# A change to a kernel

A Trainium2 kernel in Tile. Each change is traced through the code before it is run; then its result is given, and at the end why.

## The inputs

From the reference program:

~~~python
D_MODEL = 1024
BATCH = 1
SEQ = 256
DEPTH = 2
D_FF = 2816
A_CHUNK = 128
A_GROUPS = 4
A_GROUP_DIM = 128
A_WIDTH = A_GROUPS * A_GROUP_DIM
B_WINDOW = 128
B_Q_HEADS = 8
B_KV_HEADS = 2
B_HEAD_DIM = 64
B_Q_PER_KV = B_Q_HEADS // B_KV_HEADS
B_WIDTH = B_Q_HEADS * B_HEAD_DIM
B_KV_WIDTH = B_KV_HEADS * B_HEAD_DIM
C_CHUNK = 128
C_HEADS = 4
C_QK_DIM = 128
C_V_DIM = 256
C_QK_WIDTH = C_HEADS * C_QK_DIM
C_V_WIDTH = C_HEADS * C_V_DIM
SPLIT_SIZES = (A_WIDTH, A_WIDTH,
               B_WIDTH, B_KV_WIDTH, B_KV_WIDTH,
               C_QK_WIDTH, C_QK_WIDTH, C_V_WIDTH, C_V_WIDTH,
               3 * D_MODEL)
IN_WIDTH = sum(SPLIT_SIZES)
NORM_EPS = 1e-6
GN_EPS = 1e-5
kernel_name = "hybrid_gmlp_swa_retention_macaron"
_first_inputs = setup_inputs
_narrow_inputs = setup_inputs
~~~

The reference program's inputs, by name, type and shape:

~~~text
x: float32 [1, 256, 1024]
ffn1_norm: float32 [2, 1024]
ffn1_w_in: float32 [2, 1024, 5632]
ffn1_w_out: float32 [2, 2816, 1024]
mix_norm: float32 [2, 1024]
w_in: float32 [2, 1024, 7936]
b_gate: float32 [2, 3072]
gmlp_v_norm: float32 [2, 512]
gmlp_w_s: float32 [2, 4, 128, 128]
gmlp_b_s: float32 [2, 4, 128]
attn_sinks: float32 [2, 8]
ret_gn: float32 [2, 1024]
w_branch_a: float32 [2, 512, 1024]
w_branch_b: float32 [2, 512, 1024]
w_branch_c: float32 [2, 1024, 1024]
w_out: float32 [2, 1024, 1024]
ffn2_norm: float32 [2, 1024]
ffn2_w_in: float32 [2, 1024, 5632]
ffn2_w_out: float32 [2, 2816, 1024]
final_norm: float32 [1024]
~~~

## The kernel

This version passes the check below.

~~~python
from contextlib import ExitStack
import numpy as np
import concourse.bass as bass
import concourse.tile as tile
from concourse import mybir
from concourse._compat import with_exitstack
F32 = mybir.dt.float32
F32R = mybir.dt.float32r
AF = mybir.ActivationFunctionType
ALU = mybir.AluOpType
AX = mybir.AxisListType
P = 128
D = 1024
T = 256
L = 2
DFF = 2816
KD = D // P
KF = DFF // P
NORM_EPS = 1e-6
GN_EPS = 1e-5
A_U, A_V, B_Q, B_K, B_V = 0, 512, 1024, 1536, 1664
C_Q, C_K, C_V, C_G, GATE = 1792, 2304, 2816, 3840, 4864
UNIT = 1024
CHUNK = 2
WAIT = 1
STEPS = 1
NEG = -1.0e30
V_N1, V_NM, V_N2, V_BG, V_GN, V_LEN = 0, 8, 16, 24, 48, 56
K_DIST, K_DEC, K_QW, K_KW, K_LEN = 0, 256, 768, 1280, 1284
LAST = [(0, 512), (512, 256), (768, 256)]
@with_exitstack
def trunk(ctx: ExitStack, tc: tile.TileContext, xt, wst, vecs, rows, fin, wsp, consts, out):
    nc = tc.nc
    n_units = wst.shape[0] * CHUNK
    cp = ctx.enter_context(tc.tile_pool(name="cp", bufs=1))
    xp = ctx.enter_context(tc.tile_pool(name="xp", bufs=1))
    rawp = ctx.enter_context(tc.tile_pool(name="rawp", bufs=3))
    wp = ctx.enter_context(tc.tile_pool(name="wp", bufs=4))
    big = ctx.enter_context(tc.tile_pool(name="big", bufs=9))
    low = ctx.enter_context(tc.tile_pool(name="low", bufs=5))
    tmp = ctx.enter_context(tc.tile_pool(name="tmp", bufs=2))
    sml = ctx.enter_context(tc.tile_pool(name="sml", bufs=4))
    psa = ctx.enter_context(tc.tile_pool(name="psa", bufs=3, space=bass.MemoryType.PSUM))
    psb = ctx.enter_context(tc.tile_pool(name="psb", bufs=2, space=bass.MemoryType.PSUM))
    def t8(name, shape=(P, 8, T), dt=F32):
        return big.tile(list(shape), dt, tag="t8", name=name)
    def t4(name, shape, dt=F32):
        return low.tile(list(shape), dt, tag="t4", name=name)
    def halves(name, src):
        t = t4(name, (P, 2, 512), F32R)
        nc.scalar.copy(t[:, 0], src)
        nc.vector.tensor_tensor(t[:, 1], src, t[:, 0].bitcast(F32), ALU.subtract)
        return t
    def mm3(o, a, b, start, stop):
        mm(o, a[0], b[0], start, False)
        mm(o, a[0], b[1], False, False)
        mm(o, a[1], b[0], False, stop)
    def tm(name, shape=(P, 2, T), dt=F32):
        return tmp.tile(list(shape), dt, tag="tm", name=name)
    def ps(name, shape=(P, 512)):
        return psb.tile(list(shape), F32, tag="ps", name=name)
    class Split:
        def __init__(self, name, n, pool=None):
            if pool is None:
                self.tiles = [t8(f"{name}{i}", (P, 4, 2, T), F32R) for i in range((n + 3) // 4)]
                self.per = 4
            else:
                self.tiles = [pool.tile([P, n, 2, T], F32R, tag="xs", name=name)]
                self.per = n
        def both(self, k):
            return self.tiles[k // self.per][:, k % self.per]
        def part(self, k, i, n=1):
            k0 = k % self.per
            t = self.tiles[k // self.per]
            return t[:, k0, i, :] if n == 1 else t[:, k0 : k0 + n, i, :]
        def put(self, k, n, src):
            hi = self.part(k, 0, n)
            nc.scalar.copy(hi, src)
            nc.vector.tensor_tensor(self.part(k, 1, n), src, hi.bitcast(F32), ALU.subtract)
    side = []
    def start(gen):
        side.append(gen)
    def tick():
        left = STEPS
        for g in list(side):
            try:
                if next(g) is not WAIT:
                    left -= 1
                    if left == 0:
                        return
            except StopIteration:
                side.remove(g)
    def finish(gen):
        if gen in side:
            side.remove(gen)
            for _ in gen:
                pass
    state = {"unit": 0, "raw": None, "at": UNIT, "hi": None, "lo": None}
    def unit():
        u = state["unit"]
        if u:
            tick()
        state["unit"] += 1
        pieces = 2 if u == 0 else 1
        if u % CHUNK == 0 and u:
            raw = rawp.tile([P, CHUNK, UNIT], F32, tag="raw", name=f"raw{u}")
            nc.sync.dma_start(raw, wst[u // CHUNK].rearrange("p (a b) -> p a b", a=CHUNK))
            state["raw"] = raw
        src = state["raw"][:, u % CHUNK, :]
        hi = wp.tile([P, UNIT], F32R, tag="hi", name=f"whi{u}")
        lo = wp.tile([P, UNIT], F32R, tag="lo", name=f"wlo{u}")
        w = UNIT // pieces
        for i in range(pieces):
            sl = slice(i * w, (i + 1) * w)
            nc.scalar.copy(hi[:, sl], src[:, sl])
            nc.vector.tensor_tensor(lo[:, sl], src[:, sl], hi[:, sl].bitcast(F32), ALU.subtract)
            if u == 0:
                take_first(i)
        state.update(hi=hi, lo=lo, at=0)
    def weights(width):
        if state["at"] == UNIT:
            unit()
        a = state["at"]
        state["at"] = a + width
        return state["hi"][:, a : a + width], state["lo"][:, a : a + width]
    def mm(o, a, b, start, stop):
        nc.tensor.matmul(o, a, b, start=start, stop=stop, skip_group_check=True)
    def feat(name, nk, xs, paired=True):
        ac = psa.tile([P, 2, 2, T], F32, tag="acc", name=name)
        for k in range(nk):
            hi, lo = weights(2 * P)
            for c in range(2):
                if paired:
                    mm(ac[:, c], hi[:, c * P : (c + 1) * P], xs.both(k), k == 0, False)
                else:
                    for i in range(2):
                        mm(ac[:, c, 0, :], hi[:, c * P : (c + 1) * P], xs.part(k, i), k == 0 and i == 0, False)
                mm(ac[:, c, 0, :], lo[:, c * P : (c + 1) * P], xs.part(k, 0), False, k == nk - 1)
        return ac
    def join(out_ap, ac):
        nc.scalar.copy(out_ap, ac[:, :, 1, :])
        nc.vector.tensor_tensor(out_ap, ac[:, :, 0, :], out_ap, ALU.add)
    def toks(name, nk, xs, width, apart=0):
        if apart:
            ac = [ps(f"{name}{s}") for s in range(2)]
        else:
            t = psa.tile([P, 2, 512], F32, tag="acc", name=name)
            ac = [t[:, s] for s in range(2)]
        def add(k, s, hi, lo):
            a, b = [xs.part(k, i)[:, s * P : (s + 1) * P] for i in range(2)]
            o = ac[s][:, 0:width]
            mm(o, a, hi, k == 0, False)
            mm(o, b, hi, False, False)
            mm(o, a, lo, False, k == nk - 1)
        for k in range(nk - apart):
            w = weights(width)
            for s in range(2):
                add(k, s, *w)
        ends = [(k, weights(width)) for k in range(nk - apart, nk)]
        for s in range(2):
            for k, w in ends:
                add(k, s, *w)
        return ac
    vec = cp.tile([P, L * V_LEN], F32, name="vec")
    nc.scalar.dma_start(vec, vecs)
    xT = xp.tile([P, KD, T], F32, name="xT")
    raw = rawp.tile([P, CHUNK, UNIT], F32, tag="raw", name="raw0")
    state["raw"] = raw
    for x0, x1, w0, w1 in ((0, 2, 0, 512), (2, 4, 512, 1024), (4, 8, 1024, 2048)):
        nc.sync.dma_start(xT[:, x0:x1, :], xt[:, x0:x1, :])
        nc.sync.dma_start(raw.rearrange("p a b -> p (a b)")[:, w0:w1], wst[0][:, w0:w1])
    con = cp.tile([P, K_LEN], F32, name="con")
    ones = cp.tile([P, 1], F32, name="ones")
    nc.vector.memset(ones, 1.0)
    nhalf = cp.tile([P, 2], F32, name="nhalf")
    nc.vector.memset(nhalf, -0.5)
    ident = cp.tile([P, P], F32, name="ident")
    nc.gpsimd.memset(ident, 1.0)
    nc.gpsimd.affine_select(
        ident, ident, pattern=[[-1, P]], compare_op=ALU.is_equal, fill=0.0, base=0, channel_multiplier=1
    )
    keys = cp.tile([P, 2, 2, T], F32R, name="keys")
    vals = cp.tile([P, 2, 2, 2, P], F32R, name="vals")
    zero = tm("zero", (P, 512))
    nc.gpsimd.memset(zero, 0.0)
    for i in range(2):
        nc.vector.tensor_copy(keys[:, i].rearrange("p a b -> p (a b)"), zero)
        nc.vector.tensor_copy(vals[:, i].rearrange("p a b c -> p (a b c)"), zero)
    def vcol(l, at, c):
        i = l * V_LEN + at + c
        return vec[:, i : i + 1]
    class Norm:
        def __init__(self, l, at, name):
            self.l, self.at, self.name = l, at, name
            self.xs = Split(f"xs{name}", KD, xp)
            self.sq = sml.tile([P, 2, T], F32, tag="sq", bufs=1, name=f"sq{name}")
            self.rb = self.rt = None
        def take(self, c):
            g = vcol(self.l, self.at, c)
            hi = self.xs.part(c, 0)
            nc.scalar.activation(hi, xT[:, c, :], AF.Copy, scale=g)
            nc.vector.scalar_tensor_tensor(
                self.xs.part(c, 1), xT[:, c, :], g, hi.bitcast(F32), ALU.mult, ALU.subtract
            )
        def square(self, c):
            xv = xT[:, c : c + 2, :]
            if c == 0:
                nc.scalar.activation(self.sq, xv, AF.Square)
            else:
                s = tm(f"s{self.name}_{c}")
                nc.scalar.activation(s, xv, AF.Square)
                nc.vector.tensor_tensor(self.sq, self.sq, s, ALU.add)
        def steps(self, wait=1):
            for _ in range(wait):
                yield WAIT
            n = self.name
            p1 = ps(f"ms{n}")
            for s in range(2):
                for j in range(2):
                    mm(p1[:, s : s + 1], self.sq[:, j, s * P : (s + 1) * P], ones, j == 0, j == 1)
            ms = sml.tile([P, 2], F32, tag="ms", name=f"msb{n}")
            nc.vector.tensor_scalar(ms, p1[:, 0:2], 1.0 / D, NORM_EPS, ALU.mult, ALU.add)
            rt = sml.tile([P, 2], F32, tag="rt", name=f"rt{n}")
            nc.gpsimd.tensor_tensor(rt, ms, nhalf, ALU.pow)
            yield
            p2 = ps(f"rb{n}")
            for s in range(2):
                mm(p2[:, s * P : (s + 1) * P], rt[:, s : s + 1].to_broadcast([P, P]), ident, True, True)
            rb = sml.tile([P, T], F32, tag="rb", bufs=2, name=f"rbs{n}")
            nc.vector.tensor_copy(rb, p2[:, 0:T])
            self.rb, self.rt = rb, rt
    def wide(rb):
        return rb[:, None, :].to_broadcast([P, 2, T])
    def ffn_in(st):
        n = st.name
        norm = st.steps()
        start(norm)
        h = Split(f"h{n}", KF)
        s2 = None
        for f in range(KF):
            if f % 2 == 0:
                s2 = tmp.tile([P, 2, 2, T], F32, tag="s2", name=f"s2{n}{f}")
            ac = feat(f"f{n}{f}", KD, st.xs)
            join(s2[:, f % 2], ac)
            if f % 2 == 0:
                continue
            finish(norm)
            a, b = s2[:, :, 0, :], s2[:, :, 1, :]
            nc.vector.tensor_tensor(a, a, wide(st.rb), ALU.mult)
            nc.scalar.activation(a, a, AF.Silu)
            nc.vector.tensor_tensor(a, a, b, ALU.mult)
            h.put(f - 1, 2, a)
        return h
    def ffn(st, nxt):
        n = st.name
        h = ffn_in(st)
        rh = sml.tile([P, T], F32, tag="rh", name=f"rh{n}", bufs=1)
        nc.vector.tensor_scalar(rh, st.rb, 0.5, None, ALU.mult)
        for c in range(0, KD, 2):
            ac = feat(f"o{n}{c}", KF, h)
            t = tm(f"ot{n}{c}")
            join(t, ac)
            nc.vector.tensor_tensor(t, t, wide(rh), ALU.mult)
            nc.vector.tensor_tensor(xT[:, c : c + 2, :], xT[:, c : c + 2, :], t, ALU.add)
            nxt.take(c)
            nxt.take(c + 1)
            nxt.square(c)
    def ffn_last(st):
        gain = t8("gain", (P, D))
        nc.sync.dma_start(gain, fin)
        y = t8("y", (P, 2, D))
        def turn():
            yield
            for s in range(2):
                for q in range(2):
                    yield
                    p = ps(f"xt{s}{q}")
                    for j in range(4):
                        nc.tensor.transpose(
                            p[:, j * P : (j + 1) * P], xT[:, 4 * q + j, s * P : (s + 1) * P], ident
                        )
                    nc.scalar.copy(y[:, s, q * 512 : (q + 1) * 512], p)
        turning = turn()
        start(turning)
        h = ffn_in(st)
        finish(turning)
        rh = sml.tile([P, 2], F32, tag="rs", name="rhl")
        nc.vector.tensor_scalar(rh, st.rt, 0.5, None, ALU.mult)
        cuts = LAST
        ss = sml.tile([P, 2, 4], F32, tag="ss", name="ssl")
        for i, (c0, w) in enumerate(cuts):
            ac = toks(f"ol{i}", KF, h, w, apart=8 if i == 2 else 0)
            for s in range(2):
                v = y[:, s, c0 : c0 + w]
                nc.vector.scalar_tensor_tensor(v, ac[s][:, 0:w], rh[:, s : s + 1], v, ALU.mult, ALU.add)
                q = tm(f"ql{i}{s}", (P, w))
                nc.scalar.activation(q, v, AF.Square, accum_out=ss[:, s, i : i + 1])
                if i == 0:
                    nc.gpsimd.tensor_tensor(v, v, gain[:, c0 : c0 + w], ALU.mult)
                elif i == 1:
                    nc.vector.tensor_tensor(v, v, gain[:, c0 : c0 + w], ALU.mult)
                    nc.vector.tensor_tensor(
                        ss[:, s, 3:4], ss[:, s, 0:1], ss[:, s, 1:2], ALU.add
                    )
        for s in range(2):
            r = sml.tile([P, 1], F32, tag="fr", name=f"fr{s}")
            nc.vector.tensor_tensor(r, ss[:, s, 2:3], ss[:, s, 3:4], ALU.add)
            nc.vector.tensor_scalar(r, r, 1.0 / D, NORM_EPS, ALU.mult, ALU.add)
            nc.gpsimd.tensor_tensor(r, r, nhalf[:, 0:1], ALU.pow)
            v = y[:, s, 768:1024]
            nc.vector.scalar_tensor_tensor(v, v, r, gain[:, 768:1024], ALU.mult, ALU.mult)
            nc.scalar.mul(y[:, s, 0:384], y[:, s, 0:384], r)
            nc.vector.tensor_scalar(y[:, s, 384:768], y[:, s, 384:768], r, None, ALU.mult)
            (nc.sync if s else nc.scalar).dma_start(out[s * P : (s + 1) * P, :], y[:, s, :])
    def layer_rows(l):
        both = t8(f"row{l}", (P, 2048))
        row, ws = both[:, 0:1032], both[:, 1536:2048].rearrange("p (g t) -> p g t", g=4)
        if l == 0:
            nc.sync.dma_start(con, consts)
        nc.sync.dma_start(row, rows[l])
        nc.sync.dma_start(ws, wsp[l])
        nc.gpsimd.affine_select(
            ws, ws, pattern=[[0, 4], [1, P]], compare_op=ALU.is_ge, fill=0.0,
            base=0, channel_multiplier=-1,
        )
        return row, ws
    def mixer(l, st, nxt):
        xs = st.xs
        row, ws = layer_rows(l)
        vn_row, bs_row, sink = row[:, 0:512], row[:, 512:1024], row[:, 1024:1032]
        norm = st.steps()
        start(norm)
        have = set()
        def scaled(name, nk, dst, scale=None):
            for c in range(0, dst.shape[1], 2):
                d = dst[:, c : c + 2, :]
                join(d, feat(f"{name}{c}", nk, xs))
                finish(norm)
                if scale is None:
                    nc.vector.tensor_tensor(d, d, wide(st.rb), ALU.mult)
                else:
                    nc.vector.scalar_tensor_tensor(d, d, scale, wide(st.rb), ALU.mult, ALU.mult)
                yield c
        qk = t8(f"cqk{l}")
        cq, ck = qk[:, 0:4, :], qk[:, 4:8, :]
        cv = [t8(f"cv{l}{i}", (P, 2, 1024), F32R) for i in range(2)]
        on = t8(f"on{l}", (P, 2, 1024))
        def retention():
            dec = con[:, K_DEC : K_DEC + 512].rearrange("p (h t) -> p h t", h=4)
            sd = []
            for ci in range(2):
                yield
                p = ps(f"cs{l}{ci}", (P, 4, P))
                for h in range(4):
                    mm(p[:, h, :], ck[:, h, ci * P : (ci + 1) * P], cq[:, h, ci * P : (ci + 1) * P], True, True)
                s = tm(f"sd{l}{ci}", (P, 4, P))
                nc.vector.tensor_tensor(s, p, dec, ALU.mult)
                sd.append(halves(f"sp{l}{ci}", s.rearrange("p h t -> p (h t)")))
            yield
            p = ps(f"kt{l}", (P, 4, P))
            for h in range(4):
                nc.tensor.transpose(p[:, h, :], ck[:, h, 0:P], ident)
            kt = tm(f"kt{l}", (P, 4, P))
            kw = con[:, K_KW : K_KW + 4]
            nc.vector.tensor_tensor(kt, p, kw[:, :, None].to_broadcast([P, 4, P]), ALU.mult)
            kt = halves(f"kp{l}", kt.rearrange("p h t -> p (h t)"))
            qw = tm(f"qw{l}", (P, 4, P))
            nc.vector.tensor_tensor(
                qw, cq[:, :, P:T], con[:, K_QW : K_QW + 512].rearrange("p (h t) -> p h t", h=4), ALU.mult
            )
            qw = halves(f"qp{l}", qw.rearrange("p h t -> p (h t)"))
            S = t8(f"S{l}", (P, 2, 2, 2, T), F32R)
            def at(t, h):
                return [t[:, i, h * P : (h + 1) * P] for i in range(2)]
            def values(ci, h):
                return [c[:, ci, h * T : (h + 1) * T] for c in cv]
            while "cv" not in have:
                yield WAIT
            for i in range(2):
                yield
                p = ps(f"kv{l}{i}", (P, 2, T))
                for j in range(2):
                    h = 2 * i + j
                    mm3(p[:, j, :], at(kt, h), values(0, h), True, True)
                nc.scalar.copy(S[:, i, 0], p)
                nc.vector.tensor_tensor(S[:, i, 1], p, S[:, i, 0].bitcast(F32), ALU.subtract)
            for ci in range(2):
                for i in range(2):
                    yield
                    p = ps(f"co{l}{ci}{i}", (P, 2, T))
                    for j in range(2):
                        h = 2 * i + j
                        mm3(p[:, j, :], at(sd[ci], h), values(ci, h), True, ci == 0)
                        if ci == 1:
                            mm3(p[:, j, :], at(qw, h), [S[:, i, a, j] for a in range(2)], False, True)
                    mv = sml.tile([P, 2, 2], F32, tag="mv", name=f"mv{l}{ci}{i}")
                    for j in range(2):
                        stt = sml.tile([P, 6], F32, tag="st", name=f"st{l}{ci}{i}{j}")
                        nc.vector.bn_stats(stt, p[:, j, :])
                        nc.vector.bn_aggr(mv[:, j, :], stt)
                    rs = sml.tile([P, 2], F32, tag="rs", name=f"rs{l}{ci}{i}")
                    nc.vector.tensor_scalar(rs, mv[:, :, 1], GN_EPS, None, ALU.add)
                    nc.gpsimd.tensor_tensor(rs, rs, nhalf, ALU.pow)
                    nb = sml.tile([P, 2], F32, tag="nb", name=f"nb{l}{ci}{i}")
                    nc.vector.scalar_tensor_tensor(nb, mv[:, :, 0], -1.0, rs, ALU.mult, ALU.mult)
                    for j in range(2):
                        h = 2 * i + j
                        nc.scalar.activation(
                            on[:, ci, h * T : (h + 1) * T], p[:, j, :], AF.Identity,
                            scale=rs[:, j : j + 1], bias=nb[:, j : j + 1],
                        )
        for _ in scaled(f"cq{l}", KD, cq):
            pass
        for _ in scaled(f"ck{l}", KD, ck, float(P) ** -0.5):
            pass
        ret = retention()
        start(ret)
        for b in range(2):
            o = toks(f"cv{l}{b}", KD, xs, 512)
            for s in range(2):
                hi, lo = [c[:, s, b * 512 : (b + 1) * 512] for c in cv]
                r = st.rt[:, s : s + 1]
                nc.scalar.activation(hi, o[s], AF.Copy, scale=r)
                nc.vector.scalar_tensor_tensor(lo, o[s], r, hi.bitcast(F32), ALU.mult, ALU.subtract)
        have.add("cv")
        bqs = Split(f"bqs{l}", 4)
        for c in (0, 2):
            bq = tm(f"bq{l}{c}")
            for _ in scaled(f"bq{l}{c}", KD, bq, 0.125):
                pass
            bqs.put(c, 2, bq)
        bk = tm(f"bk{l}", (P, 2, P))
        o = toks(f"bkv{l}", KD, xs, T)
        for s in range(2):
            r = st.rt[:, s : s + 1]
            nc.scalar.activation(bk[:, s, :], o[s][:, 0:P], AF.Copy, scale=r)
            for g in range(2):
                v = o[s][:, P + g * 64 : P + (g + 1) * 64]
                hi, lo = [vals[:, i, s, g, g * 64 : (g + 1) * 64] for i in range(2)]
                nc.scalar.activation(hi, v, AF.Copy, scale=r)
                nc.vector.scalar_tensor_tensor(lo, v, r, hi.bitcast(F32), ALU.mult, ALU.subtract)
        bs = Split(f"bs{l}", 4)
        def attention():
            yield
            p = ps(f"bk{l}")
            for s in range(2):
                nc.tensor.transpose(p[:, s * P : (s + 1) * P], bk[:, s, :], ident)
            for g in range(2):
                rows_g = slice(g * 64, (g + 1) * 64)
                hi = keys[rows_g, 0, g, :]
                nc.scalar.copy(hi, p[rows_g, 0:T])
                nc.vector.tensor_tensor(keys[rows_g, 1, g, :], p[rows_g, 0:T], hi.bitcast(F32), ALU.subtract)
            dist = con[:, K_DIST : K_DIST + T]
            for blk in range(2):
                w = P if blk == 0 else T
                d = dist[:, T - w : T]
                sc = (t8 if blk else t4)(f"sc{l}{blk}", (P, 8, w))
                for c in range(4):
                    yield
                    p = ps(f"bs{l}{blk}{c}", (P, 2, w))
                    q = [bqs.part(c, i)[:, blk * P : (blk + 1) * P] for i in range(2)]
                    mm3(p, q, [keys[:, i, :, 0:w] for i in range(2)], True, True)
                    for g in range(2):
                        h = 4 * g + c
                        nc.vector.scalar_tensor_tensor(
                            sc[:, h, :], d, 2.0 ** -(h + 1), p[:, g, :], ALU.mult, ALU.add
                        )
                m = sml.tile([P, 8], F32, tag="m", name=f"m{l}{blk}")
                nc.vector.tensor_reduce(m, sc, AX.X, ALU.max)
                nc.vector.tensor_tensor(m, m, sink, ALU.max)
                e = sml.tile([P, 8], F32, tag="e", name=f"e{l}{blk}")
                nc.vector.tensor_tensor(e, sink, m, ALU.subtract)
                nc.scalar.activation(e, e, AF.Exp)
                nm = sml.tile([P, 8], F32, tag="nm", name=f"nm{l}{blk}")
                nc.vector.tensor_scalar(nm, m, -1.0, None, ALU.mult)
                su = sml.tile([P, 8], F32, tag="su", name=f"su{l}{blk}")
                for h in range(8):
                    nc.scalar.activation(
                        sc[:, h, :], sc[:, h, :], AF.Exp, bias=nm[:, h : h + 1], accum_out=su[:, h : h + 1]
                    )
                yield WAIT
                yield WAIT
                nc.vector.tensor_tensor(su, su, e, ALU.add)
                nc.vector.reciprocal(su, su)
                for h in range(8):
                    nc.scalar.mul(sc[:, h, :], sc[:, h, :], su[:, h : h + 1])
                yield WAIT
                po = ps(f"po{l}{blk}", (P, 4, P))
                last = None
                for g in range(2):
                    for kb in range(w // P):
                        yield
                        p = ps(f"pt{l}{blk}{g}{kb}", (P, 4, P))
                        for c in range(4):
                            nc.tensor.transpose(p[:, c, :], sc[:, 4 * g + c, kb * P : (kb + 1) * P], ident)
                        pt = halves(f"pT{l}{blk}{g}{kb}", p.rearrange("p c k -> p (c k)"))
                        if last:
                            mm3(*last)
                        last = (
                            po,
                            [vals[:, i, kb, g] for i in range(2)],
                            [pt[:, i] for i in range(2)],
                            g + kb == 0, g == 1 and kb == w // P - 1,
                        )
                yield
                mm3(*last)
                hi = bs.tiles[0][:, :, 0, blk * P : (blk + 1) * P]
                lo = bs.tiles[0][:, :, 1, blk * P : (blk + 1) * P]
                nc.scalar.copy(hi, po)
                nc.vector.tensor_tensor(lo, po, hi.bitcast(F32), ALU.subtract)
        att = attention()
        start(att)
        vn = []
        o = toks(f"av{l}", KD, xs, 512)
        for s in range(2):
            vg = t4(f"vg{l}{s}", (P, 512))
            nc.scalar.activation(vg, o[s], AF.Gelu_apprx_tanh, scale=st.rt[:, s : s + 1])
            sq = tm(f"vq{l}{s}", (P, 512))
            ss = sml.tile([P, 1], F32, tag="fr", name=f"ss{l}{s}")
            nc.scalar.activation(sq, vg, AF.Square, accum_out=ss)
            nc.vector.tensor_scalar(ss, ss, 1.0 / 512, NORM_EPS, ALU.mult, ALU.add)
            nc.gpsimd.tensor_tensor(ss, ss, nhalf[:, 0:1], ALU.pow)
            nc.vector.scalar_tensor_tensor(vg, vg, ss, vn_row, ALU.mult, ALU.mult)
            vn.append(vg)
        au = t4(f"au{l}", (P, 4, T))
        for c in scaled(f"au{l}", KD, au):
            nc.scalar.activation(au[:, c : c + 2, :], au[:, c : c + 2, :], AF.Gelu_apprx_tanh)
        as_ = Split(f"as{l}", 4)
        def spatial():
            for i in range(2):
                yield
                p = ps(f"sp{l}{i}", (P, 2, 2, P))
                for j in range(2):
                    g = 2 * i + j
                    for s in range(2):
                        mm(p[:, j, s, :], vn[s][:, g * P : (g + 1) * P], ws[:, g, :], True, True)
                t = tm(f"at{l}{i}", (P, 2, 2, P))
                for j in range(2):
                    g = 2 * i + j
                    b = bs_row[:, g * P : (g + 1) * P]
                    nc.vector.tensor_tensor(
                        t[:, j], p[:, j], b[:, None, :].to_broadcast([P, 2, P]), ALU.add
                    )
                t = t.rearrange("p a b c -> p a (b c)")
                nc.vector.tensor_tensor(t, t, au[:, 2 * i : 2 * i + 2, :], ALU.mult)
                as_.put(2 * i, 2, t)
        spat = spatial()
        start(spat)
        cg = t8(f"cg{l}")
        cs = Split(f"cs{l}", KD)
        def gated(c):
            yield
            p = ps(f"ct{l}{c}", (P, 2, T))
            for j in range(2):
                f = c + j
                for ci in range(2):
                    nc.tensor.transpose(
                        p[:, j, ci * P : (ci + 1) * P], on[:, ci, f * P : (f + 1) * P], ident
                    )
            t = tm(f"cx{l}{c}")
            for j in range(2):
                f = c + j
                nc.vector.scalar_tensor_tensor(
                    t[:, j, :], p[:, j, :], vcol(l, V_GN, f), cg[:, f, :], ALU.mult, ALU.mult
                )
            cs.put(c, 2, t)
        ctg = []
        for c in scaled(f"cg{l}", KD, cg):
            nc.scalar.activation(cg[:, c : c + 2, :], cg[:, c : c + 2, :], AF.Silu)
            finish(ret)
            g = gated(c)
            start(g)
            ctg.append(g)
        gates = []
        for br in range(3):
            gt = t8(f"g{l}{br}")
            for c in scaled(f"g{l}{br}", KD, gt):
                for j in range(2):
                    nc.scalar.activation(
                        gt[:, c + j, :], gt[:, c + j, :], AF.Sigmoid,
                        bias=vcol(l, V_BG, 8 * br + c + j),
                    )
            gates.append(gt)
        for g in (*ctg, spat, att):
            finish(g)
        ms = Split(f"ms{l}", KD)
        for c in range(0, KD, 2):
            m = tmp.tile([P, 2, T], F32, tag="s2", name=f"m{l}{c}")
            join(m, feat(f"yc{l}{c}", KD, cs))
            nc.vector.tensor_tensor(m, m, gates[2][:, c : c + 2, :], ALU.mult)
            for br, ys in ((0, as_), (1, bs)):
                t = tm(f"yt{br}{l}{c}")
                ac = feat(f"y{br}{l}{c}", 4, ys, paired=False)
                nc.vector.tensor_tensor(t, ac[:, :, 0, :], gates[br][:, c : c + 2, :], ALU.mult)
                nc.vector.tensor_tensor(m, m, t, ALU.add)
            ms.put(c, 2, m)
        for c in range(0, KD, 2):
            ac = feat(f"mo{l}{c}", KD, ms)
            xv = xT[:, c : c + 2, :]
            nc.vector.tensor_tensor(xv, ac[:, :, 0, :], xv, ALU.add)
            nc.vector.tensor_tensor(xv, ac[:, :, 1, :], xv, ALU.add)
            nxt.take(c)
            nxt.take(c + 1)
            nxt.square(c)
    st = Norm(0, V_N1, "a0")
    def take_first(i):
        for c in ((0, 1), (2, 3, 4, 5, 6, 7))[i]:
            st.take(c)
    def squares():
        for c in range(0, KD, 2):
            st.square(c)
        yield
    start(squares())
    for l in range(L):
        nxt = Norm(l, V_NM, f"b{l}")
        ffn(st, nxt)
        st, nxt = nxt, Norm(l, V_N2, f"c{l}")
        mixer(l, st, nxt)
        st = nxt
        if l + 1 < L:
            nxt = Norm(l + 1, V_N1, f"a{l + 1}")
            ffn(st, nxt)
            st = nxt
    ffn_last(st)
    assert state["unit"] == n_units
def _consts():
    f = np.float32
    k = np.zeros((P, K_LEN), f)
    d = (np.arange(P)[:, None] + P - np.arange(T)[None, :]).astype(f)
    k[:, K_DIST : K_DIST + T] = np.where((d >= 0) & (d < P), -d, f(NEG * 256))
    lg = np.log(f(1) - np.exp2(f(-5) - np.arange(4, dtype=f)), dtype=f)
    i = np.arange(P, dtype=f)
    dd = i[None, :] - i[:, None]
    dec = np.where(dd[None] >= 0, np.exp(lg[:, None, None] * np.maximum(dd, f(0))[None], dtype=f), f(0))
    k[:, K_DEC : K_DEC + 512] = dec.transpose(1, 0, 2).reshape(P, 512)
    k[:, K_QW : K_QW + 512] = np.exp(lg[:, None] * (i[None, :] + f(1)), dtype=f).reshape(1, 512)
    k[:, K_KW : K_KW + 4] = np.exp(lg[None, :] * (f(P - 1) - i)[:, None], dtype=f)
    return k
def _stream(x):
    blocks = []
    def add(w, cols):
        kc = w.shape[0] // P
        b = w.reshape(kc, P, w.shape[1])[:, :, cols].transpose(1, 0, 2)
        blocks.append(b.reshape(P, -1))
    def ffn(wi, wo, cuts):
        for f in range(KF):
            a = np.arange(f * P, (f + 1) * P)
            add(wi, np.concatenate([a, DFF + a]))
        for b, n in cuts:
            add(wo, slice(b, b + n))
    def run(w, at, n, step=T):
        for b in range(at, at + n, step):
            add(w, slice(b, b + step))
    quarters = [(b, T) for b in range(0, D, T)]
    for l in range(L):
        ffn(x["ffn1_w_in"][l], x["ffn1_w_out"][l], quarters)
        w = x["w_in"][l]
        run(w, C_Q, 512)
        run(w, C_K, 512)
        run(w, C_V, 1024, 512)
        q = (B_Q + np.arange(512).reshape(2, 4, 64).transpose(1, 0, 2)).reshape(-1)
        add(w, q[:T])
        add(w, q[T:])
        run(w, B_K, 256)
        run(w, A_V, 512, 512)
        run(w, A_U, 512)
        run(w, C_G, 1024)
        run(w, GATE, 3 * D)
        wb = x["w_branch_b"][l].reshape(2, 4, 64, D).transpose(1, 0, 2, 3).reshape(512, D)
        for b in range(0, D, T):
            for w in (x["w_branch_c"][l], x["w_branch_a"][l], wb):
                run(w, b, T)
        run(x["w_out"][l], 0, D)
        ffn(x["ffn2_w_in"][l], x["ffn2_w_out"][l], quarters if l + 1 < L else LAST)
    total = sum(b.shape[1] for b in blocks)
    step = CHUNK * UNIT
    wst = np.empty((total // step, P, step), np.float32)
    at = 0
    for b in blocks:
        done = 0
        while done < b.shape[1]:
            c, o = divmod(at, step)
            n = min(step - o, b.shape[1] - done)
            wst[c, :, o : o + n] = b[:, done : done + n]
            at += n
            done += n
    return wst
def kernel(**inputs):
    import concourse.bacc as bacc
    from concourse.bass_utils import run_bass_kernel_spmd as run
    x = {k: np.asarray(v) for k, v in inputs.items()}
    def cols(v):
        return v.reshape(-1, P).T
    vecs = [
        cols(x[n][l])
        for l in range(L)
        for n in ("ffn1_norm", "mix_norm", "ffn2_norm", "b_gate", "ret_gn")
    ]
    rows = np.stack(
        [
            np.broadcast_to(
                np.concatenate([x["gmlp_v_norm"][l], x["gmlp_b_s"][l].reshape(-1), x["attn_sinks"][l]]),
                (P, 1032),
            )
            for l in range(L)
        ]
    )
    arrays = {
        "in_x": x["x"][0].T.reshape(KD, P, T).transpose(1, 0, 2),
        "in_w": _stream(x),
        "in_vecs": np.concatenate(vecs, axis=1),
        "in_rows": rows,
        "in_fin": np.broadcast_to(x["final_norm"], (P, D)),
        "in_ws": x["gmlp_w_s"].transpose(0, 3, 1, 2),
        "in_consts": _consts(),
    }
    arrays = {k: np.ascontiguousarray(v) for k, v in arrays.items()}
    nc = bacc.Bacc("TRN2", target_bir_lowering=False, num_devices=1)
    args = [
        nc.dram_tensor(k, v.shape, mybir.dt.from_np(v.dtype), kind="ExternalInput").ap()
        for k, v in arrays.items()
    ]
    args.append(nc.dram_tensor("out_0", (T, D), F32, kind="ExternalOutput").ap())
    with tile.TileContext(nc, schedule_with_timeline_sim=True) as tc:
        trunk(tc, *args)
    r = run(nc, [arrays], core_ids=[0])
    return np.asarray(r.results[0]["out_0"]).reshape(1, T, D)
~~~

## The check

Each version is built for the chip and then run in the instruction-level simulator with its race detector on. The run must end, and the outputs must be finite and agree with the reference within bounds. A version can fail by a data race, a semaphore race, a deadlock, NaN or inf, wrong values, a read of memory that it has not written, or a refusal by the build. The simulator fills memory that was never written with NaN and refuses most reads of bytes that still belong to an earlier tile. Tile gives a tile its slot at its first write; tiles of one tag take their slots in the order in which the code first writes them, while other ready work may be reordered; a deadlock over slots is found when the kernel is built.

## Change 1, to the kernel above

~~~diff
--- before.py
+++ after.py
@@ -23,7 +23,7 @@
 UNIT = 1024
 CHUNK = 2
 WAIT = 1
-STEPS = 1
+STEPS = 2
 NEG = -1.0e30
 V_N1, V_NM, V_N2, V_BG, V_GN, V_LEN = 0, 8, 16, 24, 48, 56
 K_DIST, K_DEC, K_QW, K_KW, K_LEN = 0, 256, 768, 1280, 1284
@@ -37,7 +37,7 @@
     rawp = ctx.enter_context(tc.tile_pool(name="rawp", bufs=3))
     wp = ctx.enter_context(tc.tile_pool(name="wp", bufs=4))
     big = ctx.enter_context(tc.tile_pool(name="big", bufs=9))
-    low = ctx.enter_context(tc.tile_pool(name="low", bufs=5))
+    low = ctx.enter_context(tc.tile_pool(name="low", bufs=6))
     tmp = ctx.enter_context(tc.tile_pool(name="tmp", bufs=2))
     sml = ctx.enter_context(tc.tile_pool(name="sml", bufs=4))
     psa = ctx.enter_context(tc.tile_pool(name="psa", bufs=3, space=bass.MemoryType.PSUM))
@@ -226,7 +226,7 @@
             p2 = ps(f"rb{n}")
             for s in range(2):
                 mm(p2[:, s * P : (s + 1) * P], rt[:, s : s + 1].to_broadcast([P, P]), ident, True, True)
-            rb = sml.tile([P, T], F32, tag="rb", bufs=2, name=f"rbs{n}")
+            rb = sml.tile([P, T], F32, tag="rb", bufs=1, name=f"rbs{n}")
             nc.vector.tensor_copy(rb, p2[:, 0:T])
             self.rb, self.rt = rb, rt
     def wide(rb):
@@ -341,88 +341,6 @@
                 else:
                     nc.vector.scalar_tensor_tensor(d, d, scale, wide(st.rb), ALU.mult, ALU.mult)
                 yield c
-        qk = t8(f"cqk{l}")
-        cq, ck = qk[:, 0:4, :], qk[:, 4:8, :]
-        cv = [t8(f"cv{l}{i}", (P, 2, 1024), F32R) for i in range(2)]
-        on = t8(f"on{l}", (P, 2, 1024))
-        def retention():
-            dec = con[:, K_DEC : K_DEC + 512].rearrange("p (h t) -> p h t", h=4)
-            sd = []
-            for ci in range(2):
-                yield
-                p = ps(f"cs{l}{ci}", (P, 4, P))
-                for h in range(4):
-                    mm(p[:, h, :], ck[:, h, ci * P : (ci + 1) * P], cq[:, h, ci * P : (ci + 1) * P], True, True)
-                s = tm(f"sd{l}{ci}", (P, 4, P))
-                nc.vector.tensor_tensor(s, p, dec, ALU.mult)
-                sd.append(halves(f"sp{l}{ci}", s.rearrange("p h t -> p (h t)")))
-            yield
-            p = ps(f"kt{l}", (P, 4, P))
-            for h in range(4):
-                nc.tensor.transpose(p[:, h, :], ck[:, h, 0:P], ident)
-            kt = tm(f"kt{l}", (P, 4, P))
-            kw = con[:, K_KW : K_KW + 4]
-            nc.vector.tensor_tensor(kt, p, kw[:, :, None].to_broadcast([P, 4, P]), ALU.mult)
-            kt = halves(f"kp{l}", kt.rearrange("p h t -> p (h t)"))
-            qw = tm(f"qw{l}", (P, 4, P))
-            nc.vector.tensor_tensor(
-                qw, cq[:, :, P:T], con[:, K_QW : K_QW + 512].rearrange("p (h t) -> p h t", h=4), ALU.mult
-            )
-            qw = halves(f"qp{l}", qw.rearrange("p h t -> p (h t)"))
-            S = t8(f"S{l}", (P, 2, 2, 2, T), F32R)
-            def at(t, h):
-                return [t[:, i, h * P : (h + 1) * P] for i in range(2)]
-            def values(ci, h):
-                return [c[:, ci, h * T : (h + 1) * T] for c in cv]
-            while "cv" not in have:
-                yield WAIT
-            for i in range(2):
-                yield
-                p = ps(f"kv{l}{i}", (P, 2, T))
-                for j in range(2):
-                    h = 2 * i + j
-                    mm3(p[:, j, :], at(kt, h), values(0, h), True, True)
-                nc.scalar.copy(S[:, i, 0], p)
-                nc.vector.tensor_tensor(S[:, i, 1], p, S[:, i, 0].bitcast(F32), ALU.subtract)
-            for ci in range(2):
-                for i in range(2):
-                    yield
-                    p = ps(f"co{l}{ci}{i}", (P, 2, T))
-                    for j in range(2):
-                        h = 2 * i + j
-                        mm3(p[:, j, :], at(sd[ci], h), values(ci, h), True, ci == 0)
-                        if ci == 1:
-                            mm3(p[:, j, :], at(qw, h), [S[:, i, a, j] for a in range(2)], False, True)
-                    mv = sml.tile([P, 2, 2], F32, tag="mv", name=f"mv{l}{ci}{i}")
-                    for j in range(2):
-                        stt = sml.tile([P, 6], F32, tag="st", name=f"st{l}{ci}{i}{j}")
-                        nc.vector.bn_stats(stt, p[:, j, :])
-                        nc.vector.bn_aggr(mv[:, j, :], stt)
-                    rs = sml.tile([P, 2], F32, tag="rs", name=f"rs{l}{ci}{i}")
-                    nc.vector.tensor_scalar(rs, mv[:, :, 1], GN_EPS, None, ALU.add)
-                    nc.gpsimd.tensor_tensor(rs, rs, nhalf, ALU.pow)
-                    nb = sml.tile([P, 2], F32, tag="nb", name=f"nb{l}{ci}{i}")
-                    nc.vector.scalar_tensor_tensor(nb, mv[:, :, 0], -1.0, rs, ALU.mult, ALU.mult)
-                    for j in range(2):
-                        h = 2 * i + j
-                        nc.scalar.activation(
-                            on[:, ci, h * T : (h + 1) * T], p[:, j, :], AF.Identity,
-                            scale=rs[:, j : j + 1], bias=nb[:, j : j + 1],
-                        )
-        for _ in scaled(f"cq{l}", KD, cq):
-            pass
-        for _ in scaled(f"ck{l}", KD, ck, float(P) ** -0.5):
-            pass
-        ret = retention()
-        start(ret)
-        for b in range(2):
-            o = toks(f"cv{l}{b}", KD, xs, 512)
-            for s in range(2):
-                hi, lo = [c[:, s, b * 512 : (b + 1) * 512] for c in cv]
-                r = st.rt[:, s : s + 1]
-                nc.scalar.activation(hi, o[s], AF.Copy, scale=r)
-                nc.vector.scalar_tensor_tensor(lo, o[s], r, hi.bitcast(F32), ALU.mult, ALU.subtract)
-        have.add("cv")
         bqs = Split(f"bqs{l}", 4)
         for c in (0, 2):
             bq = tm(f"bq{l}{c}")
@@ -510,6 +428,88 @@
                 nc.vector.tensor_tensor(lo, po, hi.bitcast(F32), ALU.subtract)
         att = attention()
         start(att)
+        qk = t8(f"cqk{l}")
+        cq, ck = qk[:, 0:4, :], qk[:, 4:8, :]
+        cv = [t8(f"cv{l}{i}", (P, 2, 1024), F32R) for i in range(2)]
+        on = t8(f"on{l}", (P, 2, 1024))
+        def retention():
+            dec = con[:, K_DEC : K_DEC + 512].rearrange("p (h t) -> p h t", h=4)
+            sd = []
+            for ci in range(2):
+                yield
+                p = ps(f"cs{l}{ci}", (P, 4, P))
+                for h in range(4):
+                    mm(p[:, h, :], ck[:, h, ci * P : (ci + 1) * P], cq[:, h, ci * P : (ci + 1) * P], True, True)
+                s = tm(f"sd{l}{ci}", (P, 4, P))
+                nc.vector.tensor_tensor(s, p, dec, ALU.mult)
+                sd.append(halves(f"sp{l}{ci}", s.rearrange("p h t -> p (h t)")))
+            yield
+            p = ps(f"kt{l}", (P, 4, P))
+            for h in range(4):
+                nc.tensor.transpose(p[:, h, :], ck[:, h, 0:P], ident)
+            kt = tm(f"kt{l}", (P, 4, P))
+            kw = con[:, K_KW : K_KW + 4]
+            nc.vector.tensor_tensor(kt, p, kw[:, :, None].to_broadcast([P, 4, P]), ALU.mult)
+            kt = halves(f"kp{l}", kt.rearrange("p h t -> p (h t)"))
+            qw = tm(f"qw{l}", (P, 4, P))
+            nc.vector.tensor_tensor(
+                qw, cq[:, :, P:T], con[:, K_QW : K_QW + 512].rearrange("p (h t) -> p h t", h=4), ALU.mult
+            )
+            qw = halves(f"qp{l}", qw.rearrange("p h t -> p (h t)"))
+            S = t8(f"S{l}", (P, 2, 2, 2, T), F32R)
+            def at(t, h):
+                return [t[:, i, h * P : (h + 1) * P] for i in range(2)]
+            def values(ci, h):
+                return [c[:, ci, h * T : (h + 1) * T] for c in cv]
+            while "cv" not in have:
+                yield WAIT
+            for i in range(2):
+                yield
+                p = ps(f"kv{l}{i}", (P, 2, T))
+                for j in range(2):
+                    h = 2 * i + j
+                    mm3(p[:, j, :], at(kt, h), values(0, h), True, True)
+                nc.scalar.copy(S[:, i, 0], p)
+                nc.vector.tensor_tensor(S[:, i, 1], p, S[:, i, 0].bitcast(F32), ALU.subtract)
+            for ci in range(2):
+                for i in range(2):
+                    yield
+                    p = ps(f"co{l}{ci}{i}", (P, 2, T))
+                    for j in range(2):
+                        h = 2 * i + j
+                        mm3(p[:, j, :], at(sd[ci], h), values(ci, h), True, ci == 0)
+                        if ci == 1:
+                            mm3(p[:, j, :], at(qw, h), [S[:, i, a, j] for a in range(2)], False, True)
+                    mv = sml.tile([P, 2, 2], F32, tag="mv", name=f"mv{l}{ci}{i}")
+                    for j in range(2):
+                        stt = sml.tile([P, 6], F32, tag="st", name=f"st{l}{ci}{i}{j}")
+                        nc.vector.bn_stats(stt, p[:, j, :])
+                        nc.vector.bn_aggr(mv[:, j, :], stt)
+                    rs = sml.tile([P, 2], F32, tag="rs", name=f"rs{l}{ci}{i}")
+                    nc.vector.tensor_scalar(rs, mv[:, :, 1], GN_EPS, None, ALU.add)
+                    nc.gpsimd.tensor_tensor(rs, rs, nhalf, ALU.pow)
+                    nb = sml.tile([P, 2], F32, tag="nb", name=f"nb{l}{ci}{i}")
+                    nc.vector.scalar_tensor_tensor(nb, mv[:, :, 0], -1.0, rs, ALU.mult, ALU.mult)
+                    for j in range(2):
+                        h = 2 * i + j
+                        nc.scalar.activation(
+                            on[:, ci, h * T : (h + 1) * T], p[:, j, :], AF.Identity,
+                            scale=rs[:, j : j + 1], bias=nb[:, j : j + 1],
+                        )
+        for _ in scaled(f"cq{l}", KD, cq):
+            pass
+        for _ in scaled(f"ck{l}", KD, ck, float(P) ** -0.5):
+            pass
+        ret = retention()
+        start(ret)
+        for b in range(2):
+            o = toks(f"cv{l}{b}", KD, xs, 512)
+            for s in range(2):
+                hi, lo = [c[:, s, b * 512 : (b + 1) * 512] for c in cv]
+                r = st.rt[:, s : s + 1]
+                nc.scalar.activation(hi, o[s], AF.Copy, scale=r)
+                nc.vector.scalar_tensor_tensor(lo, o[s], r, hi.bitcast(F32), ALU.mult, ALU.subtract)
+        have.add("cv")
         vn = []
         o = toks(f"av{l}", KD, xs, 512)
         for s in range(2):
@@ -655,13 +655,13 @@
     for l in range(L):
         ffn(x["ffn1_w_in"][l], x["ffn1_w_out"][l], quarters)
         w = x["w_in"][l]
-        run(w, C_Q, 512)
-        run(w, C_K, 512)
-        run(w, C_V, 1024, 512)
         q = (B_Q + np.arange(512).reshape(2, 4, 64).transpose(1, 0, 2)).reshape(-1)
         add(w, q[:T])
         add(w, q[T:])
         run(w, B_K, 256)
+        run(w, C_Q, 512)
+        run(w, C_K, 512)
+        run(w, C_V, 1024, 512)
         run(w, A_V, 512, 512)
         run(w, A_U, 512)
         run(w, C_G, 1024)
~~~

### Trace

1. Hunks in order.
   - `STEPS` 1→2: up to two side generators advance per tick.
   - `low` 5→6: one more `t4` slot.
   - `rb` `bufs` 2→1.
   - The retention block (`cqk`, `cv`, `on`, `retention`, the cq/ck/cv projections) moves below `start(att)`.
   - `_stream`: the B_Q and B_K runs now precede C_Q, C_K, C_V.

2. Does the stream match its readers? The kernel now reads bq0, bq2, bkv, cq, ck, cv, av. The host writes `q[:T]`, `q[T:]`, B_K, C_Q, C_K, C_V, A_V. The chunk widths are 256, 256, 256, 256, 256, 512, 512, as read. The unit total is unchanged, so the final assert holds.

3. Space, in bytes per partition.
   - cp: 448+5152+32+32+512+4096+4096 = 14368.
   - xp: 8192+16384 = 24576.
   - rawp: 24576. wp: 32768. big: 9×8192 = 73728. low: 6×4096 = 24576.
   - tmp: 4096+8192 = 12288.
   - sml: sq 2048, rb 1024, rh 1024, eight small tags of four 32-byte slots 1024, m/e/nm/su 512, giving 5632.
   - The total is 212512. The Trainium skill's SBUF page leaves about 208 KiB, so about 300 bytes remain. PSUM stays at 3×2+2 = 8 banks.

4. Can one `rb` slot block? A new `rb` is written only inside `steps()`, started by the following `ffn_in` or `mixer`. In `ffn` the old one is last read by `rh`; in the mixer by the last gate multiply. Both precede the next write and do not depend on it. Closed.

5. Does two-step ticking disturb the first norm? Tick 1 runs `squares`, then the norm yields WAIT. At tick 2 `squares` ends and the norm reads `sq`, already accumulated. In `ffn_last`, `turning` and `norm` each use one `ps` tile at a time, and `finish(norm)` still precedes reads of `st.rb`.

6. Ticks after `start(att)`: cq K1–4, ck K5–8, cv K9–16, av K17–20, au K21–24. Attention:
   - K2 writes keys, K3–K6 write scores of block 0, K8 normalizes.
   - K10 and K11 make pT, K12 writes `bs`.
   - K13–K16 score block 1, K18 normalizes.
   - K20–K23 make four pT, K24 ends.

   `bk` and `vals` are written before `start(att)`, so K2 has its data.

7. Retention starts before K9: K10 sp0, K11 sp1, K12 kp and qp, then WAIT until `have.add("cv")`. K18 and K19 do kv0 and kv1, K20–K23 the four co steps. cq and ck are complete before `start(ret)`, and cv before K17.

8. Does `t4` run out? After K20, sp0, sp1, kp, qp and pT00 are listed; vg0 and vg1 would make seven. Correction: kp is read only by kv, so it is free after K19. The live set is sp0, sp1, qp, pT00, vg0, vg1: exactly six.

9. K21 asks for pT01 with six held. pT00 is released by `mm3(*last)`, written after `halves`. Does that matmul depend on pT01? It needs pT00, `vals` and `po`. The `ps` order is pt01, po, co01: pt01 takes the slot of pt00, po that of co00, whose reads need only small tiles and `on`. The matmul can run, pT00 is freed, pT01 follows, then pt01's bank frees and co01 releases sp0.

10. K22: sp1, qp, vg0, vg1, pT01, pT10 are six, and mm3 releases pT01. Then `au` makes six. K23: pT11 waits for pT10, whose matmul accumulates into the already held `po`; it has no dependence on pT11. co11 then frees sp1 and qp. At K12 the earlier sc0, pT00 and pT10 have gone, so kp and qp fit.

11. `ps` while `po` is live: every retention and spatial step uses one bank and evacuates it, so the second slot turns over. `po` has its own bank, so other groups' start flags do not clear its bits; the Trainium skill's PSUM page limits that clearing to the bank written.

12. `t8`: row, bqs, qk, bs, cv0, cv1, sc1, S, on make nine, and qk is free after K12, bqs after K16. Retention ends at K23, freeing S and both cv before cg and cs. Later bs, as, cs×2, three gates and ms×2 make nine, with row, on and cg finished. `tm`: `bk` is released at K2, before retention uses the tag.

13. Layer 1 rewrites `keys` and `vals` after layer 0's attention has ended, at K24; these are persistent tiles with tracked reads.

14. Forecast: no fault was found. The riskiest new access is the first write of pT01 with all six `t4` slots held; `mm3(*last)`, free of pT01, closes it. The space margin of about 300 bytes is the residual risk.

Verdict before the run: it passes the check (chance of passing: 83 in 100).

### Result

The version passed the check.

## Why change 1 passed

A near version deadlocked:

~~~text
DeadlockException: Deadlock detected!
Tile co001_2574 (needed by I-2575, InstMatmult from kernel.py::127) is waiting for a slot of tag 'ps' of pool 'psb' (bufs=2); all of that tag's slots are held by po01_2472, pt0101_2563.
Tile pT0101_2568 (needed by I-2569, InstTensorCopy from kernel.py::51) is waiting for a slot of tag 't4' of pool 'low' (bufs=5); all of that tag's slots are held by qp0_2280, sp00_2204, sp01_2241, vg00_2545, vg01_2553.
Tile cg02_2831 (needed by I-2849, InstMatmult from kernel.py::127) is waiting for a slot of tag 'acc' of pool 'psa' (bufs=3); all of that tag's slots are held by au00_2562, au02_2679, cg00_2773.
[cut]
~~~

From that version to this one:

~~~diff
--- before.py
+++ after.py
@@ -38,5 +38,5 @@
     wp = ctx.enter_context(tc.tile_pool(name="wp", bufs=4))
     big = ctx.enter_context(tc.tile_pool(name="big", bufs=9))
-    low = ctx.enter_context(tc.tile_pool(name="low", bufs=5))
+    low = ctx.enter_context(tc.tile_pool(name="low", bufs=6))
     tmp = ctx.enter_context(tc.tile_pool(name="tmp", bufs=2))
     sml = ctx.enter_context(tc.tile_pool(name="sml", bufs=4))
@@ -227,5 +227,5 @@
             for s in range(2):
                 mm(p2[:, s * P : (s + 1) * P], rt[:, s : s + 1].to_broadcast([P, P]), ident, True, True)
-            rb = sml.tile([P, T], F32, tag="rb", bufs=2, name=f"rbs{n}")
+            rb = sml.tile([P, T], F32, tag="rb", bufs=1, name=f"rbs{n}")
             nc.vector.tensor_copy(rb, p2[:, 0:T])
             self.rb, self.rt = rb, rt
~~~

The tightest place is attention block 1 running beside retention. In one tick, attention writes `pT0101` and then retention writes `co001`.

The near version's message shows the cycle on tag `t4` with five slots. `qp0`, `sp00`, `sp01`, `vg00` and `vg01` hold them all, so the copy into `pT0101` cannot start. That copy must empty `pt0101`, which with `po01` holds both `ps` slots, so `co001` cannot start. `co001` is the last reader of `sp00`, through `mm3(p[:, j, :], at(sd[ci], h), ...)`. The two `vg` tiles wait for the matmuls of `spatial`, whose `ps` tiles are first written after `co001`.

`bufs=6` on `low` breaks the cycle. Once `pT0100` has been consumed into `po01`, five tiles remain and the sixth slot takes `pT0101`. Its copies empty `pt0101`, `co001` runs, and `sp00` is freed.

The extra slot costs 4096 bytes. By count the pools then take 212512 of about 212992 bytes. With `rb` at `bufs=2` they would take 213536, over that limit (not run). One `rb` slot is enough because the old tile's last reads, at `rh` or the last gate multiply, come before the next `steps()` writes it. The rule on slots comes from the message and the code.

On a chip. No chip run of this version is shown, and a pass in the simulator leaves that open.

The trace in hindsight. The forecast was right, and for the real cause. Steps 8 and 9 decided it: they count six `t4` tiles around `pT01`, give the `ps` order as pt01, po, co01, and show that `mm3(*last)` does not depend on `pT01`. The near message confirms that order, with `po01` and `pt0101` holding the banks while `co001` waits. The byte sum in step 3 recounts to 212512, leaving about 300. The ticks in steps 6 and 7 also recount correctly. The pass settles the doubt over the space margin and over the single `rb` slot in the build and the simulator.

To carry over. When side generators are made to advance together, list the live tiles of each shared tag at every tick, and check whether a full SBUF tag can keep a PSUM bank from being emptied. When a slot is added, add up the pools in bytes against the SBUF limit.
